# A change to a kernel

A Trainium2 kernel in Tile for eight cores. Each change is traced through the code before it is run; then its result is given, and at the end why.

## The inputs

From the reference program:

~~~python
D_MODEL = 1024
BATCH = 1
SEQ = 256
DEPTH = 1
GRID_W = 64
CTX_LEN = 256
D_MIX = D_MODEL
D_FOURIER = D_MIX // 4
FOURIER_GROUPS = 4
D_FG = D_FOURIER // FOURIER_GROUPS
HEAD_DIM = 64
NA_HEADS = (D_MIX // 2) // HEAD_DIM
D_NA = NA_HEADS * HEAD_DIM
D_CONV = D_MIX - D_FOURIER - D_NA
CONV_WIDTH = 3
D_IN_PROJ = D_FOURIER + 3 * D_NA + 3 * D_CONV
NA_KH = 8
NA_KW = 16
NA_QB = 16
NA_KB = 32
N_GROUPS = 4
EXPERTS_PER_GROUP = 8
N_EXPERTS = N_GROUPS * EXPERTS_PER_GROUP
TOP_K = 2
D_EXPERT = 512
EPS = 1e-6
NEG_INF = -1e30
kernel_name = "hybrid_fourier_natten_shortconv_hmoe_dit"
_drawn_inputs = setup_float32
def setup_float32(seed: int = 0) -> dict:
    key = jax.random.key(0)
    ks = jax.random.split(key, 24)
    d = D_MODEL
    nrm = lambda k, shape, s: jax.random.normal(k, shape, jnp.float32) * s
    return {
        "x": nrm(ks[0], (BATCH, SEQ, d), 1.0),
        "c": nrm(ks[1], (BATCH, d), 1.0),
        "ctx": nrm(ks[2], (BATCH, CTX_LEN, d), 1.0),
        "c_ctx": nrm(ks[3], (d,), 1.0),
        "w_ada": nrm(ks[4], (DEPTH, d, 6 * d), 0.5 * d ** -0.5),
        "b_ada": nrm(ks[5], (DEPTH, 6 * d), 0.02),
        "norm1": 1.0 + nrm(ks[6], (DEPTH, d), 0.05),
        "norm2": 1.0 + nrm(ks[7], (DEPTH, d), 0.05),
        "w_in": nrm(ks[8], (DEPTH, d, D_IN_PROJ), d ** -0.5),
        "w_fourier": nrm(ks[9], (DEPTH, D_FOURIER, D_FOURIER), D_FOURIER ** -0.5),
        "w_conv": nrm(ks[10], (DEPTH, CONV_WIDTH, D_CONV), CONV_WIDTH ** -0.5),
        "rpb": nrm(ks[11], (DEPTH, NA_HEADS, 2 * NA_KH - 1, 2 * NA_KW - 1), 0.1),
        "w_out": nrm(ks[12], (DEPTH, D_MIX, d), D_MIX ** -0.5),
        "w_rg": nrm(ks[13], (DEPTH, d, N_GROUPS), d ** -0.5),
        "b_rg": nrm(ks[14], (DEPTH, N_GROUPS), 0.01),
        "w_re": nrm(ks[15], (DEPTH, d, N_EXPERTS), d ** -0.5),
        "b_re": nrm(ks[16], (DEPTH, N_EXPERTS), 0.01),
        "w_gate": nrm(ks[17], (DEPTH, N_EXPERTS, d, D_EXPERT), d ** -0.5),
        "w_up": nrm(ks[18], (DEPTH, N_EXPERTS, d, D_EXPERT), d ** -0.5),
        "w_down": nrm(ks[19], (DEPTH, N_EXPERTS, D_EXPERT, d), D_EXPERT ** -0.5),
        "norm_final": 1.0 + nrm(ks[20], (d,), 0.05),
    }
def setup_float32(seed=0):
    import zlib
    import numpy as np
    out = dict(_drawn_inputs(seed))
    spreads = {}
    factors = {'norm2': 2.891, 'rpb': 8.0, 'b_rg': 8.0, 'b_re': 5.854}
    for name, (base, spread) in spreads.items():
        noise = np.random.default_rng([zlib.crc32(name.encode()), seed]).standard_normal(out[name].shape)
        drawn = base * np.exp(spread * noise) if base else spread * noise
        out[name] = __import__('jax').numpy.asarray(drawn.astype(out[name].dtype))
    for name, factor in factors.items():
        out[name] = (out[name] * factor).astype(out[name].dtype)
    return out
def setup_inputs():
    return {k: jnp.asarray(v).astype(jnp.bfloat16) for k, v in setup_float32(0).items()}
~~~

## The kernel

This version passes the check below. Parts that the changes do not touch are left out, as marked.

~~~python
import math
import ml_dtypes
import numpy as np
import concourse.bass as bass
import concourse.tile as tile
from concourse import mybir
F = mybir.dt.float32
R = mybir.dt.float32r
I32 = mybir.dt.int32
B = mybir.dt.bfloat16
H = mybir.dt.float16
A = mybir.ActivationFunctionType
Op = mybir.AluOpType
AX = mybir.AxisListType
ET = mybir.EngineType
GROUPS = [list(range(8))]
EPS = 1e-6
CAP = 32
INFLIGHT = 4
EXPSET = "natural_log_exp_and_others"
def input_shard_spec():
    all8 = ("core_a", "core_b", "hbm")
    return {
        "c": (None, all8),
        "c_ctx": (all8,),
        "w_ada": (None, all8, None),
        "w_gate": (None, all8, None, None),
        "w_up": (None, all8, None, None),
        "w_down": (None, all8, None, None),
    }
def _tables():
# ... lines 32 to 39 left out
    start = np.clip(qc - 8, 0, 48)
    valid = (kc[None, :] >= start[:, None]) & (kc[None, :] < start[:, None] + 16)
    vm = valid.astype(np.float64)
    iota = np.tile(np.arange(1.0, CAP + 1.0), (128, 1))
    lims = np.tile(CAP * np.arange(1.0, 8.0), (128, 1))
# ... lines 45 to 58 left out
    tabs = np.concatenate([dft, cs4.reshape(128, 256)], 1)
    return small, tabs.astype(np.float16)
def kernel(tc, ins, outs):
    nc = tc.nc
# ... lines 63 to 68 left out
    V, S, G, PE, SY = nc.vector, nc.scalar, nc.gpsimd, nc.tensor, nc.sync
    with tc.sbuf_pool(name="sb", bufs=1) as sb, tc.psum_pool(name="ps", bufs=4) as pp, tc.manual_schedule(engines={ET.PE, ET.Activation, ET.DVE, ET.SP}):
        share = {'xt': 'g0', 'xg': 'g0', 'ct': 'g1', 'wir': 'g2', 'wi': 'g3', 'xall': 'g3', 'wada': 'g4', 'evA': 'g4', 'xm': 'g5', 'evB': 'g5', 'jk': 'g7', 'pt': 'g7', 'G0': 'g7', 'wA': 'g8', 'yo': 'g8', 'wB': 'g9', 'lga': 'g10', 'pr0': 'g12', 'pr1': 'g13', 'hh': 'g14', 'gbt': 'g15', 'chp': 'g16', 'c3': 'g17', 'pkA': 'g18', 'pkB': 'g19', 'stw': 'g19', 'qT': 'g20', 'Gr': 'g20', 'vtok': 'g21', 'x1q': 'g21', 'dgh': 'g22', 'xsT': 'g22', 'dgl': 'g23', 'x1': 'g23', 'kT': 'g24', 'fdup': 'g28', 'xat': 'g28', 'vT': 'g26', 'wfo': 'g29', 'xa': 'g29', 'fT': 'g31', 'lgp': 'g31', 'si': 'g12', 'he': 'g14', 'heT': 'g15', 'xgx': 'g0', 'G0x': 'g7', 'Grx': 'g20', 'stwx': 'g21', 'six': 'g12', 'hex': 'g25', 'heTx': 'g24', 'g2b': 'g4', 'sel': 'g5', 'x1s': 'g26', 'yin': 'g9', 'fin': 'g2', 'ysl0': 'g16', 'ysl768': 'g17', 'yslx': 'g1', 'ysl512': 'g26', 'x2n': 'g18', 'x2q': 'g23', 'pk': 'g22', 'blkf': 'g13'}
        def T(shape, dt, name):
            return sb.tile(shape, dt, name=name, tag=share.get(name, name))
        turn, default = [0], [None]
        def PS(name, shape=(128, 512), dt=F, tag=None):
            turn[0] += 1
            return pp.tile(list(shape), dt, name=name, tag=tag or default[0] or ("pa", "pb")[turn[0] % 2])
        S.preload_act_table_set(EXPSET)
        c2 = T([128, 2], B, "c2")
        S.dma_start(out=c2[:, 0:1], in_=ins["c"][0].unsqueeze(1), allow_slow_non_contiguous=True)
        S.dma_start(out=c2[:, 1:2], in_=ins["c_ctx"][:].unsqueeze(1), allow_slow_non_contiguous=True)
        small = T([128, 487], B, "small")
        S.dma_start(out=small[:], in_=small_d[:])
# ... lines 84 to 99 left out
        for base, n in ((256, 64), (2048, 32), (768, 64), (1280, 64), (0, 32), (1792, 32), (2304, 32)):
            wi_cols.append((o, n, base))
            o += n
        def load_wi(i):
            o, n, base = wi_cols[i]
            SY.dma_start(out=wi[:, :, o:o + n], in_=wi_src[:, :, bass.ds(pid * n + base, n)])
        def load_x(dst, nm):
            src = ins[nm][0].rearrange("(t p) d -> p t d", p=128)
            for t in range(2):
                SY.dma_start(out=dst[:, t], in_=src[:, t])
        load_x(xt, "x")
        load_x(ct, "ctx")
# ... lines 112 to 131 left out
        for j in range(4):
            for e in range(4):
                for w, name in ((wg, "w_gate"), (wu, "w_up")):
                    src = ins[name][0, e].rearrange("(k p) f -> p k f", p=128)
                    pieces.append((w[:, e, 2 * j:2 * j + 2, :], src[:, 2 * j:2 * j + 2, :]))
        for d0, d1 in ((0, 512), (512, 768), (768, 1024)):
            for m0 in (0, 2):
                for e in range(4):
                    src = ins["w_down"][0, e].rearrange("(m p) d -> p m d", p=128)
                    sl = (slice(None), slice(m0, m0 + 2), slice(d0, d1))
                    pieces.append((wd[:, e][sl], src[sl]))
        dmas = []
        def after(inst, other, why):
            tc.add_manual_dep(inst.ins, other.ins.name, mybir.DependencyInfo(mybir.DependencyClass.Sync, mybir.DependencyReason.DATA), reason=why)
        def order(inst, other):
            tc.add_manual_dep(inst.ins, other.ins.name, mybir.DependencyInfo(mybir.DependencyClass.NoSync, mybir.DependencyReason.DATA), reason="order")
        for j, (dst, src) in enumerate(pieces):
            d = SY.dma_start(out=dst, in_=src)
            depth = INFLIGHT if j < len(pieces) - 16 else 2 * INFLIGHT
            after(d, dmas[j - depth], "pace") if j >= depth else None
            dmas.append(d)
        ones_f = T([128, 16], F, "ones_f")
        V.memset(ones_f[:], 1.0)
        ones_r = T([128, 2], R, "ones_r")
        V.tensor_copy(ones_r[:], ones_f[:, 0:2])
        ones_b = T([128, 128], B, "ones_b")
        V.memset(ones_b[:], 1.0)
        eps = T([128, 1], F, "eps")
        V.memset(eps[:], EPS)
        chp = T([96, 258], R, "chp")
        V.tensor_scalar(out=chp[64:96, 0:258:257], in0=ones_f[64:96, 0:2], scalar1=0.0, scalar2=None, op0=Op.mult)
        probe = T([128, 1], F, "probe")
        V.tensor_copy(probe[:], ones_f[:, bass.ds(pidv, 1)])
        def warm(n):
            b = PS("warm")
            for i in range(n):
                PE.matmul(b[:], ones_b[:], ones_b[:, 0:1].to_broadcast([128, 512]), start=(i == 0), stop=(i == n - 1))
        ce = T([128, 2], F, "ce")
        S.activation(ce[:], c2[:], A.Exp, scale=-1.0)
        V.tensor_scalar(out=ce[:], in0=ce[:], scalar1=1.0, scalar2=None, op0=Op.add)
        V.reciprocal(ce[:], ce[:])
        csb = T([128, 2, 2], B, "csb")
        V.tensor_tensor(out=csb[:, :, 0], in0=ce[:], in1=c2[:], op=Op.mult)
# ... lines 175 to 182 left out
        mga = T([128, 8, 32], F, "mga")
        with tc.collective(replica_groups=GROUPS, shared_outs=[mga[:]], sems=1, stream="s1") as cc:
            (r,) = cc.sems
            cc.remote_dma_broadcast_einops(mga[:], pma[:], remote_sem=r, repeat="R p f -> S p R f")
# ... lines 187 to 196 left out
        for d in late:
            after(d, last_pma, "late")
        ident_f = T([128, 128], F, "ident_f")
        V.tensor_copy(ident_f[:], ident)
# ... lines 201 to 208 left out
        dgl = T([128, 4, 128], B, "dgl")
        def sq_s(t, src):
            S.activation(jk[:, 0], src, A.Square, scale=1.0 / 32, accum_out=ss[:, t:t + 1])
        def inv_rms(v):
            sl = slice(2 * v, 2 * v + 2)
            S.activation(rstd[:, sl], ss[:, sl], A.Ln, bias=eps[:])
            S.activation(rstd[:, sl], rstd[:, sl], A.Exp, scale=-0.5)
        def diag(t):
            V.tensor_scalar(out=dgh[:, t], in0=ident_f[:], scalar1=rstd[:, t:t + 1], scalar2=None, op0=Op.mult)
            V.scalar_tensor_tensor(out=dgl[:, t], in0=ident_f[:], scalar=rstd[:, t:t + 1], in1=dgh[:, t], op0=Op.mult, op1=Op.subtract)
        psT = []
        def transposes(v, src):
            for j in range(4):
                b = PS("psT")
                psT.append(b)
                for k in range(2):
                    for t in range(2):
                        dst = b[:, 256 * k + 128 * t:256 * k + 128 * t + 128]
                        w = src[:, t, 128 * (2 * j + k):128 * (2 * j + k) + 128]
                        PE.matmul(dst, w, dgh[:, 2 * v + t], start=True, stop=False)
                        PE.matmul(dst, w, dgl[:, 2 * v + t], start=False, stop=True)
        mda = T([128, 16, 2], F, "mda")
        a1 = T([128, 8, 2], F, "a1")
        xm = T([128, 8, 512], R, "xm")
        wir = T([128, 8, 320], R, "wir")
        def modx(v, k, eng):
            src = psT[4 * v + k // 2][:, 256 * (k % 2):256 * (k % 2) + 256]
            dst = xm[:, k, 256 * v:256 * v + 256]
            if eng == 0:
                V.tensor_scalar(out=dst, in0=src, scalar1=a1[:, k, v:v + 1], scalar2=mda[:, k, v:v + 1], op0=Op.mult, op1=Op.add)
            else:
                S.activation(dst, src, A.Identity, scale=a1[:, k, v:v + 1], bias=mda[:, k, v:v + 1])
        def conv_w(i, eng):
            o, n, _ = wi_cols[i]
            return eng(wir[:, :, o:o + n], wi[:, :, o:o + n])
        sq_s(0, xt[:, 0])
        V.scalar_tensor_tensor(out=jk[:, 1], in0=xt[:, 1], scalar=1.0 / 1024, in1=xt[:, 1], op0=Op.mult, op1=Op.mult, accum_out=ss[:, 1:2])
        inv_rms(0)
        diag(0)
        diag(1)
        vec = T([128, 64], F, "vec")
        V.tensor_copy(vec[:], psv[:])
        V.tensor_scalar(out=vec[:, 8:16], in0=vec[:, 8:16], scalar1=1.0, scalar2=None, op0=Op.add)
        transposes(0, xt)
        sq_s(2, ct[:, 0])
# ... lines 254 to 258 left out
        V.tensor_reduce(out=mda[:].rearrange("p m v -> p (m v)"), in_=mga[:].rearrange("p r c -> p c r"), axis=AX.X, op=Op.add)
        V.tensor_tensor(out=mda[:], in0=mda[:], in1=vec[:, 0:16].unsqueeze(2).to_broadcast([128, 16, 2]), op=Op.add)
        V.tensor_tensor(out=a1[:], in0=mda[:, 8:16], in1=vec[:, 48:56].unsqueeze(2).to_broadcast([128, 8, 2]), op=Op.mult)
# ... lines 262 to 282 left out
        for v in range(2):
            for k in range(8):
                PE.matmul(p2[:, 256 * v:256 * v + 256], wir[:, k, 96:224], xm[:, k, 256 * v:256 * v + 256], start=(k == 0 and v == 0), stop=(k == 7 and v == 1), skip_group_check=True)
        for k in range(8):
            PE.matmul(p3[0:96, 0:256], wir[:, k, 224:320], xm[:, k, 0:256], start=(k == 0), stop=(k == 7))
        S.activation(qT[:], p1[0:64, 0:256], A.Copy, scale=0.125)
        S.copy(kT[:, 0:256], p2[0:64, 0:256])
        V.tensor_copy(kT[:, 256:512], p2[0:64, 256:512])
        S.copy(vT[64:128], p2[64:128])
        idr = T([128, 128], R, "idr")
        G.tensor_copy(idr[:], ident)
        i2r = T([32, 128], R, "i2r")
        i32 = ident[0:32, 0:32].unsqueeze(1).to_broadcast([32, 2, 32])
        G.tensor_copy(i2r[:, 0:64].rearrange("p (a q) -> p a q", a=2), i32)
        G.tensor_scalar(out=i2r[:, 64:128].rearrange("p (a q) -> p a q", a=2), in0=i32, scalar1=-1.0, scalar2=None, op0=Op.mult)
        vadd = T([128, 64], B, "vadd")
        G.tensor_scalar(out=vadd[:], in0=vmask, scalar1=-1.0, scalar2=1e30, op0=Op.add, op1=Op.mult)
# ... lines 300 to 324 left out
        for t in range(2):
            PE.matmul(pss[t][:, 0:256], perm, bias[:, 2 - 2 * t:6 - 2 * t, :].rearrange("p r c -> p (r c)"), start=True, stop=False, skip_group_check=True)
            PE.matmul(pss[t][:, 0:256], qT[:, 128 * t:128 * t + 128], kT[:, 0:256], start=False, stop=False, skip_group_check=True)
            PE.matmul(pss[t][:, 256:512], qT[:, 128 * t:128 * t + 128], kT[:, 256:512], start=False, stop=True, skip_group_check=True)
            mx.append(T([128, 1], F, f"mx{t}"))
            sm.append(T([128, 1], F, f"sm{t}"))
            pr.append(T([128, 512], R, f"pr{t}"))
            dgr.append(T([128, 128], R, f"dgr{t}"))
        S.copy(hh[64:96], p3[64:96, 0:256])
        S.activation(gbt[0:32], p3[32:64, 0:256], A.Copy, scale=0.125)
        V.tensor_copy(fT[:], p3[0:32, 0:256])
        psvv = PS("psvv")
# ... lines 337 to 339 left out
        for h in range(2):
            PE.matmul(psfe[:, 64 * h:64 * h + 64], fT[:, 0:128], i2r[:, 0:64], start=True, stop=False)
            PE.matmul(psfe[:, 64 * h:64 * h + 64], fT[:, 128:256], i2r[:, 64 * h:64 * h + 64], start=False, stop=True)
        psm2 = PS("psm2")
        for m in range(32):
# ... lines 345 to 347 left out
        for t in range(2):
            V.tensor_reduce(out=mx[t][:], in_=pss[t][:], axis=AX.X, op=Op.max, negate=True)
            S.activation(pr[t][:], pss[t][:], A.Exp, bias=mx[t][:], accum_out=sm[t][:])
        wcf = T([96, 3], F, "wcf")
        wdg = T([96, 3, 32], R, "wdg")
        order(G.tensor_copy(wcf[64:96], wcv[64:96]), bias_done)
        for w in range(3):
            wdg_done = G.tensor_scalar(out=wdg[64:96, w], in0=ident[64:96, 64:96], scalar1=wcf[64:96, w:w + 1], scalar2=None, op0=Op.mult)
        pkA = T([96, 256], H, "pkA")
        V.tensor_tensor(out=chp[64:96, 1:257], in0=p1[64:96, 0:256], in1=hh[64:96], op=Op.mult)
        for t in range(2):
            V.reciprocal(sm[t][:], sm[t][:])
            V.tensor_scalar(out=dgr[t][:], in0=ident_f[:], scalar1=sm[t][:], scalar2=None, op0=Op.mult)
        pmb = T([128, 40], F, "pmb")
        V.tensor_reduce(out=pmb[:], in_=psm2[:, 0:80].rearrange("p (a h) -> p a h", h=2), axis=AX.X, op=Op.add)
        mgb = T([128, 8, 40], F, "mgb")
        with tc.collective(replica_groups=GROUPS, shared_outs=[mgb[:]], sems=1, stream="s3") as cc:
            (r,) = cc.sems
            cc.remote_dma_broadcast_einops(mgb[:], pmb[:], remote_sem=r, repeat="R p f -> S p R f")
# ... lines 367 to 369 left out
        fdup = T([128, 128], R, "fdup")
        S.copy(fdup[:], psfe[:, 0:128])
        pt = T([128, 4, 256], R, "pt")
        psp = [PS("psp"), PS("psp")]
        psf = PS("psf")
        pso = PS("pso")
        for t in range(2):
# ... lines 377 to 379 left out
            V.tensor_copy(pt[:, 0:2, 128 * t:128 * t + 128], psp[t][:, 0:256].rearrange("p (k q) -> p k q", k=2))
            S.copy(pt[:, 2:4, 128 * t:128 * t + 128], psp[t][:, 256:512].rearrange("p (k q) -> p k q", k=2))
        pcv = PS("pcv")
        for w in range(3):
            PE.matmul(pcv[0:32, 0:256], wdg[64:96, w], chp[64:96, w:w + 256], start=(w == 0), stop=(w == 2))
        psfv = psf[:].rearrange("p (h w n) -> p w n h", h=2, w=2)
        S.copy(pkA[0:32].rearrange("p (n h) -> p n h", h=2), psfv[0:32, 0])
        S.copy(pkA[32:64].rearrange("p (n h) -> p n h", h=2), psfv[32:64, 1])
        for t in range(2):
            for kt in range(4):
                PE.matmul(pso[0:64, 128 * t:128 * t + 128], vtok[:, kt, :], pt[:, kt, 128 * t:128 * t + 128], start=(kt == 0), stop=(kt == 3))
        V.tensor_tensor(out=pkA[64:96], in0=pcv[0:32, 0:256], in1=gbt[0:32], op=Op.mult)
        evA = T([96, 8, 256], H, "evA")
        with tc.collective(replica_groups=GROUPS, shared_outs=[evA[:]], sems=1, stream="s4") as cc:
            (r,) = cc.sems
            cc.remote_dma_broadcast_einops(evA[:], pkA[:], remote_sem=r, repeat="R p f -> S p R f")
# ... lines 396 to 398 left out
        evB = T([64, 8, 256], H, "evB")
        with tc.collective(replica_groups=GROUPS, shared_outs=[evB[:]], sems=1, stream="s2") as cc:
            (r,) = cc.sems
            cc.remote_dma_broadcast_einops(evB[:], pkB[:], remote_sem=r, repeat="R p f -> S p R f")
# ... lines 403 to 407 left out
        wfT = T([128, 2, 2, 128], B, "wfT")
        S.copy(wfT[:].rearrange("p a b j -> p (a b) j"), psw[:])
        psw2 = PS("psw2")
        for a in range(2):
            for b in range(2):
                PE.matmul(psw2[:, 128 * a:128 * a + 128], wfT[:, a, b, :], wo_f[:, b, :], start=(b == 0), stop=(b == 1))
        wfo = T([128, 256], R, "wfo")
        S.copy(wfo[:], psw2[:, 0:256])
        wA = T([96, 8, 128], H, "wA")
        wAv = wA[0:64].rearrange("p (t r) d -> p r t d", t=2)
        for j in range(2):
            psw3 = PS("psw3")
            for i in range(2):
                PE.matmul(psw3[0:64, 256 * i:256 * i + 256], cs4[:, 64 * (2 * j + i):64 * (2 * j + i) + 64], wfo[:], start=True, stop=True)
            S.copy(wAv[:, 2 * j:2 * j + 2], psw3[0:64].rearrange("p (r t d) -> p r t d", r=2, t=2))
        wB = T([64, 8, 128], H, "wB")
        order(G.tensor_scalar(out=wA[64:96], in0=wo_c[64:96], scalar1=8.0, scalar2=None, op0=Op.mult), wdg_done)
        order(G.tensor_copy(wB[:], wo_a[:]), wdg_done)
        xs = T([128, 2, 128], B, "xs")
# ... lines 427 to 430 left out
        xsT = T([128, 256], F, "xsT")
        S.copy(xsT[:], psx[:].rearrange("p t q -> p (t q)"))
        mdb = T([128, 40], F, "mdb")
        V.tensor_reduce(out=mdb[:], in_=mgb[:].rearrange("p r c -> p c r"), axis=AX.X, op=Op.add)
        V.tensor_tensor(out=mdb[:, 0:32], in0=mdb[:, 0:32], in1=vec[:, 16:48], op=Op.add)
        V.tensor_tensor(out=mdb[:, 32:40], in0=mdb[:, 32:40], in1=bsp[:], op=Op.add)
# ... lines 437 to 442 left out
        V.tensor_scalar(out=a2[:], in0=own[:, 2:3], scalar1=1.0, scalar2=own[:, 4:5], op0=Op.add, op1=Op.mult)
        wra = T([128, 36], F, "wra")
        V.tensor_scalar(out=wra[:], in0=wro[:], scalar1=a2[:], scalar2=None, op0=Op.mult)
        shl = T([128, 2, 8], B, "shl")
        V.tensor_copy(shl[:, 0], mdb[:, 32:40])
        V.tensor_tensor(out=shl[:, 1], in0=mdb[:, 32:40], in1=shl[:, 0], op=Op.subtract)
        psh = PS("psh")
        for h in range(2):
            for k in range(8):
                for o, w in ((0, wrg), (4, wre)):
                    n = w.shape[2]
                    PE.matmul(psh[:, o:o + n], shl[:, h, k:k + 1].to_broadcast([128, 128]), w[:, k, :], start=(k == 0 and h == 0 and o == 0), stop=False, skip_group_check=True)
        PE.matmul(psh[:, 0:36], ones_b[0:1, :], brt[:], start=False, stop=True, skip_group_check=True)
        base = T([128, 36], F, "base")
        S.copy(base[:], psh[:, 0:36])
        warm(9)
        psmx = PS("psmx")
        for r8 in range(8):
            PE.matmul(psmx[:, 0:256], wA[:, r8, :], evA[:, r8, :], start=(r8 == 0), stop=False)
        for r8 in range(8):
            PE.matmul(psmx[:, 0:256], wB[:, r8, :], evB[:, r8, :], start=False, stop=(r8 == 7))
        x1 = T([128, 256], F, "x1")
        V.scalar_tensor_tensor(out=x1[:], in0=psmx[:, 0:256], scalar=g1, in1=xsT[:], op0=Op.mult, op1=Op.add)
        x1q = T([128, 256], R, "x1q")
        S.activation(x1q[:], x1[:], A.Square, scale=1.0 / 32)
        xa = T([128, 256], B, "xa")
        V.tensor_scalar(out=xa[:], in0=x1[:], scalar1=a2[:], scalar2=None, op0=Op.mult)
        psl = PS("psl")
        for t in range(2):
            PE.matmul(psl[:, 64 * t:64 * t + 36], x1[:, 128 * t:128 * t + 128], wra[:], start=True, stop=True)
        for t in range(2):
            PE.matmul(psl[:, 64 * t + 36:64 * t + 38], x1q[:, 128 * t:128 * t + 128], ones_r[:, 0:2], start=True, stop=True)
        lgp = T([128, 74], F, "lgp")
        V.tensor_copy(lgp[:].rearrange("p (t c) -> p t c", t=2), psl[:, 0:128].rearrange("p (t c) -> p t c", t=2)[:, :, 0:37])
        lga = T([128, 8, 74], F, "lga")
        with tc.collective(replica_groups=GROUPS, shared_outs=[lga[:]], sems=1, stream="s5") as cc:
            (r,) = cc.sems
            cc.remote_dma_broadcast_einops(lga[:], lgp[:], remote_sem=r, repeat="R p f -> S p R f")
            cc.wait_inc(r, 16, acquire=[lga[:]])
        psa = PS("psa", (128, 2, 128), B)
        for t in range(2):
            PE.transpose(psa[:, t, :], xa[:, 128 * t:128 * t + 128], ident)
        xat = T([128, 256], B, "xat")
        S.copy(xat[:], psa[:].rearrange("p t d -> p (t d)"))
        xall = T([128, 8, 256], B, "xall")
        with tc.collective(replica_groups=GROUPS, shared_outs=[xall[:]], sems=1, stream="s6") as cc:
            (r,) = cc.sems
            cc.remote_dma_broadcast_einops(xall[:], xat[:], remote_sem=r, repeat="R p f -> S p R f")
            cc.wait_inc(r, 16, acquire=[xall[:]])
        g2s = T([128, 2, 8], B, "g2s")
        V.tensor_copy(g2s[:, 0], mdb[:, 24:32])
        V.tensor_tensor(out=g2s[:, 1], in0=mdb[:, 24:32], in1=g2s[:, 0], op=Op.subtract)
        g2b = T([128, 1024], F, "g2b")
        for j in range(2):
            psg2 = PS("psg2")
            for i in range(4):
                for h in range(2):
                    PE.matmul(psg2[:, 128 * i:128 * i + 128], g2s[:, h, 4 * j + i:4 * j + i + 1].to_broadcast([128, 128]), ident, start=(h == 0), stop=(h == 1))
            S.copy(g2b[:, 512 * j:512 * j + 512], psg2[:])
        sel = T([128, 1024], B, "sel")
        G.memset(sel[:], 0.0)
        sel_done = G.tensor_copy(sel[:, bass.ds(pidg * 128, 128)], ident)
        nfb = T([128, 256], B, "nfb")
        for q in range(4):
            tail = (G.dma_start(out=nfb[32 * q:32 * q + 32], in_=ins["norm_final"][256 * q:256 * q + 256].unsqueeze(0).to_broadcast([32, 256])))
            order(tail, sel_done)
        mod4 = T([128, 32], F, "mod4")
        V.tensor_reduce(out=mod4[:], in_=ident.rearrange("p (c q) -> p q c", c=4), axis=AX.X, op=Op.add)
        blk = T([128, 4], F, "blk")
        V.tensor_reduce(out=blk[:], in_=ident.rearrange("p (e q) -> p e q", e=4), axis=AX.X, op=Op.add)
        blkf = T([128, 128], F, "blkf")
        V.tensor_copy(blkf[:].rearrange("p (c q) -> p c q", c=4), mod4[:].unsqueeze(1).to_broadcast([128, 4, 32]))
        mod16 = T([128, 16], F, "mod16")
        V.tensor_reduce(out=mod16[:], in_=ident.rearrange("p (r a) -> p a r", r=8), axis=AX.X, op=Op.add)
        sums = T([128, 2, 32], B, "sums")
        V.memset(sums[:], 0.0)
        for h in range(2):
            V.tensor_copy(sums[:, h, 16 * h:16 * h + 16], mod16[:])
        x1s = T([128, 2, 256], B, "x1s")
        V.tensor_copy(x1s[:, 0].rearrange("p (h s a) -> p s h a", h=2, s=8), x1[:].rearrange("p (s h a) -> p s h a", s=8, h=2))
        V.tensor_tensor(out=x1s[:, 1].rearrange("p (h s a) -> p s h a", h=2, s=8), in0=x1[:].rearrange("p (s h a) -> p s h a", s=8, h=2), in1=x1s[:, 0].rearrange("p (h s a) -> p s h a", h=2, s=8), op=Op.subtract)
        psq = [PS(f"psq{j}", tag="pb") for j in range(4)]
        default[0] = "pa"
        for c in range(4):
            for h in range(2):
                for i in range(2):
                    PE.matmul(psq[c][:, 256 * h:256 * h + 256], x1s[:, i, 128 * h:128 * h + 128], sel[:, 256 * c:256 * c + 256], start=(h == 0 and i == 0), stop=False, skip_group_check=True)
        L = T([128, 2, 37], F, "L")
        V.tensor_reduce(out=L[:].rearrange("p t c -> p (t c)"), in_=lga[:].rearrange("p r c -> p c r"), axis=AX.X, op=Op.add)
        rs2 = T([128, 2], F, "rs2")
        S.activation(rs2[:], L[:, :, 36], A.Ln, bias=eps[:])
        S.activation(rs2[:], rs2[:], A.Exp, scale=-0.5)
        lg = T([128, 2, 36], F, "lg")
        gm = T([128, 2], F, "gm")
        gs = T([128, 2], F, "gs")
        gk = T([128, 2, 4], F, "gk")
        em = T([128, 2, 32], F, "em")
        t8 = T([128, 2, 8], F, "t8")
        dd = T([128, 2, 9], F, "dd")
        for t in range(2):
            V.scalar_tensor_tensor(out=lg[:, t], in0=L[:, t, 0:36], scalar=rs2[:, t:t + 1], in1=base[:], op0=Op.mult, op1=Op.add)
        V.tensor_reduce(out=gm[:], in_=lg[:, :, 0:4], axis=AX.X, op=Op.max)
        V.tensor_tensor(out=dd[:, :, 0:4], in0=lg[:, :, 0:4], in1=gm[:].unsqueeze(2).to_broadcast([128, 2, 4]), op=Op.subtract)
        V.tensor_scalar(out=gk[:], in0=dd[:, :, 0:4], scalar1=0.0, scalar2=-1e30, op0=Op.is_lt, op1=Op.mult)
        V.tensor_tensor(out=em[:].rearrange("p t (g e) -> p t g e", g=4), in0=lg[:, :, 4:36].rearrange("p t (g e) -> p t g e", g=4), in1=gk[:].unsqueeze(3).to_broadcast([128, 2, 4, 8]), op=Op.add)
        for t in range(2):
            V.max(out=t8[:, t], in_=em[:, t])
        msk = T([128, 2, 4], B, "msk")
        eml = em[:, :, bass.ds(pidv * 4, 4)]
        V.tensor_tensor(out=msk[:], in0=eml, in1=t8[:, :, 1:2].to_broadcast([128, 2, 4]), op=Op.is_ge)
        warm(10)
        psn = PS("psn")
        PE.matmul(psn[:, 0:4], upper, msk[:, 0], start=True, stop=True)
        PE.matmul(psn[:, 4:8], upper, msk[:, 1], start=True, stop=False)
        PE.matmul(psn[:, 4:8], ones_b[:], msk[:, 0], start=False, stop=True)
        for t in range(2):
            PE.matmul(psn[0:1, 8:12], ones_b[:, 0:1], msk[:, t], start=(t == 0), stop=(t == 1))
        V.tensor_tensor(out=dd[:, :, 4:8], in0=eml, in1=t8[:, :, 0:1].to_broadcast([128, 2, 4]), op=Op.subtract)
        V.tensor_tensor(out=dd[:, :, 8:9], in0=t8[:, :, 1:2], in1=t8[:, :, 0:1], op=Op.subtract)
        ex = T([128, 2, 9], F, "ex")
        S.activation(ex[:], dd[:], A.Exp)
        S.preload_act_table_set("silu_and_others")
        pos = T([128, 2, 4], F, "pos")
        V.scalar_tensor_tensor(out=pos[:], in0=psn[:, 0:8].rearrange("p (t e) -> p t e", t=2), scalar=1.0, in1=msk[:], op0=Op.add, op1=Op.mult)
        w1 = T([128, 2], F, "w1")
        cmb = T([128, 2, 4], B, "cmb")
        def onehots():
            G0 = T([128, 2, 4, CAP], B, "G0")
            Gr = T([128, 2, 4, CAP], B, "Gr")
            V.tensor_tensor(out=G0[:].rearrange("p t e s -> p (t e) s"), in0=iota.unsqueeze(1).to_broadcast([128, 8, CAP]), in1=pos[:].rearrange("p t e -> p (t e)").unsqueeze(2).to_broadcast([128, 8, CAP]), op=Op.is_equal)
            V.tensor_tensor(out=Gr[:].rearrange("p t e s -> p t (e s)"), in0=G0[:].rearrange("p t e s -> p t (e s)"), in1=rs2[:].unsqueeze(2).to_broadcast([128, 2, 4 * CAP]), op=Op.mult)
            return G0, Gr
        def gather(Gr):
            xg = T([128, 8, 128], B, "xg")
            for kk in range(2):
                psx2 = PS("psx2", tag="pa")
                for j in range(4):
                    for t in range(2):
                        PE.matmul(psx2[:, 128 * j:128 * j + 128], xall[:, 4 * kk + j, 128 * t:128 * t + 128], Gr[:, t].rearrange("p e s -> p (e s)"), start=(t == 0), stop=(t == 1))
                n = 4 - 2 * kk
                V.tensor_tensor(out=xg[:, 4 * kk:4 * kk + n, :], in0=psx2[:, 0:128 * n].rearrange("p (k s) -> p k s", k=n), in1=sh2[:, 4 * kk:4 * kk + n].unsqueeze(2).to_broadcast([128, n, 128]), op=Op.add)
                for j in range(n, 4):
                    S.activation(xg[:, 4 * kk + j, :], psx2[:, 128 * j:128 * j + 128], A.Identity, bias=sh2[:, 4 * kk + j:4 * kk + j + 1])
            return xg
        def slots(G0):
            psg = PS("psg", (128, 2, 128), B, tag="pa")
            psws = PS("psws", tag="pa")
            for t in range(2):
                PE.transpose(psg[:, t, :], G0[:, t].rearrange("p e s -> p (e s)"), ident)
            for t in range(2):
                PE.matmul(psws[:, 0:4], G0[:, t].rearrange("p e s -> p (e s)"), cmb[:, t], start=(t == 0), stop=(t == 1))
            stw = T([128, 256], B, "stw")
            S.copy(stw[:].rearrange("p (h s a) -> p s h a", h=2, s=8), psg[:].rearrange("p t (s h a) -> p (t s) h a", h=2, a=16))
            wsl = T([128, 1], F, "wsl")
            wsj = T([128, 4], F, "wsj")
            V.scalar_tensor_tensor(out=wsj[:], in0=psws[:, 0:4], scalar=1.0, in1=blk[:], op0=Op.mult, op1=Op.mult, accum_out=wsl[:])
            return stw, wsl
        def gate_up(xg):
            psG, psU = PS("psG", tag="pa"), PS("psU", tag="pa")
            for k in range(8):
                for e in range(4):
                    for ps_, w in ((psG, wg), (psU, wu)):
                        PE.matmul(ps_[CAP * e:CAP * e + CAP, :], xg[:, k, CAP * e:CAP * e + CAP], w[:, e, k, :], start=(k == 0), stop=(k == 7), skip_group_check=True)
            return psG, psU
        def hidden(psG, psU, wsl):
            si = T([128, 512], F, "si")
            S.activation(si[:], psG[:], A.Silu)
            he = T([128, 512], B, "he")
            V.scalar_tensor_tensor(out=he[:], in0=si[:], scalar=wsl[:], in1=psU[:], op0=Op.mult, op1=Op.mult)
            return he
        def transposed(he):
            psh_ = PS("pshT", (128, 4, 128), B, tag="pa")
            for m in range(4):
                PE.transpose(psh_[:, m, :], he[:, 128 * m:128 * m + 128], ident)
            heT = T([128, 4, 128], B, "heT")
            V.tensor_copy(heT[:].rearrange("p m s -> p (m s)"), psh_[:].rearrange("p m s -> p (m s)"))
            return heT
        def down(psy, heT, d0, d1, m):
            for e in range(4):
                PE.matmul(psy[CAP * e:CAP * e + CAP, 0:d1 - d0], heT[:, m, CAP * e:CAP * e + CAP], wd[:, e, m, d0:d1], start=(m == 0), stop=(m == 3), skip_group_check=True)
        def scatter(psy, stw, d0, d1):
            ysl = T([128, d1 - d0], B, f"ysl{d0}")
            V.tensor_tensor(out=ysl[:], in0=psy[:, 0:d1 - d0], in1=g2b[:, d0:d1], op=Op.mult)
            for c in range(d0 // 256, d1 // 256):
                for h in range(2):
                    PE.matmul(psq[c][:, 256 * h:256 * h + 256], stw[:, 128 * h:128 * h + 128], ysl[:, 256 * c - d0:256 * c - d0 + 256], start=False, stop=True, skip_group_check=True)
            for c in range(d0 // 256, d1 // 256):
                S.copy(yo[:, 512 * c:512 * c + 256], psq[c][:, 0:256])
                V.tensor_copy(yo[:, 512 * c + 256:512 * c + 512], psq[c][:, 256:512])
        G0, Gr = onehots()
        nmax = T([1, 1], F, "nmax")
        V.tensor_reduce(out=nmax[:], in_=psn[0:1, 8:12], axis=AX.X, op=Op.max)
        warm(4)
        xg = gather(Gr)
        V.tensor_reduce(out=gs[:], in_=ex[:, :, 0:4], axis=AX.X, op=Op.add)
        V.scalar_tensor_tensor(out=w1[:], in0=ex[:, :, 8], scalar=1.0, in1=gs[:], op0=Op.add, op1=Op.mult)
        V.reciprocal(w1[:], w1[:])
        for t in range(2):
            V.scalar_tensor_tensor(out=cmb[:, t], in0=ex[:, t, 4:8], scalar=w1[:, t:t + 1], in1=msk[:, t], op0=Op.mult, op1=Op.mult)
        stw, wsl = slots(G0)
        nge = T([1, 7], F, "nge")
        V.tensor_scalar(out=nge[:], in0=lims, scalar1=nmax[:], scalar2=None, op0=Op.is_lt)
        nrd = T([1, 1], F, "nrd")
        V.tensor_reduce(out=nrd[:], in_=nge[:], axis=AX.X, op=Op.add)
        nri = T([1, 1], I32, "nri")
        V.tensor_copy(nri[:], nrd[:])
        psG, psU = gate_up(xg)
        he = hidden(psG, psU, wsl)
        nr = nc.values_load(nri[0:1, 0:1], engines=mybir.ALL_ENGINES, min_val=0, max_val=7)
        with tc.If(nr > 0):
            with tc.For_i(0, nr, 1):
                V.tensor_scalar(out=pos[:], in0=pos[:], scalar1=-float(CAP), scalar2=None, op0=Op.add)
                with tc.For_i(0, 4, 1) as e:
                    own_e = bass.ds(e, 1)
                    G0x = T([128, 2, CAP], B, "G0x")
                    Grx = T([128, 2, CAP], B, "Grx")
                    V.tensor_tensor(out=G0x[:], in0=iota.unsqueeze(1).to_broadcast([128, 2, CAP]), in1=pos[:, :, own_e].to_broadcast([128, 2, CAP]), op=Op.is_equal)
                    V.tensor_tensor(out=Grx[:], in0=G0x[:], in1=rs2[:].unsqueeze(2).to_broadcast([128, 2, CAP]), op=Op.mult)
                    psx2 = PS("psx2x", tag="pa")
                    for k in range(8):
                        for t in range(2):
                            PE.matmul(psx2[:, CAP * k:CAP * k + CAP], xall[:, k, 128 * t:128 * t + 128], Grx[:, t], start=(t == 0), stop=(t == 1))
                    xgx = T([128, 8, CAP], B, "xgx")
                    V.tensor_tensor(out=xgx[:], in0=psx2[:, 0:8 * CAP].rearrange("p (k s) -> p k s", k=8), in1=sh2.unsqueeze(2).to_broadcast([128, 8, CAP]), op=Op.add)
                    psg = PS("psgx", (128, 2, 128), B, tag="pa")
                    psws = PS("pswsx", tag="pa")
                    for t in range(2):
                        PE.transpose(psg[0:CAP, t, :], G0x[:, t], ident)
                    for t in range(2):
                        PE.matmul(psws[0:CAP, 0:1], G0x[:, t], cmb[:, t, own_e], start=(t == 0), stop=(t == 1))
                    stwx = T([CAP, 256], B, "stwx")
                    S.copy(stwx[:].rearrange("p (h s a) -> p s h a", h=2, s=8), psg[0:CAP].rearrange("p t (s h a) -> p (t s) h a", h=2, a=16))
                    wslx = T([CAP, 1], F, "wslx")
                    V.tensor_copy(wslx[:], psws[0:CAP, 0:1])
                    psG, psU = PS("psGx", tag="pa"), PS("psUx", tag="pa")
                    for k in range(8):
                        for ps_, w in ((psG, wg), (psU, wu)):
                            PE.matmul(ps_[0:CAP, :], xgx[:, k, :], w[:, own_e, k, :].rearrange("p o f -> p (o f)"), start=(k == 0), stop=(k == 7))
                    six = T([CAP, 512], F, "six")
                    S.activation(six[:], psG[0:CAP], A.Silu)
                    hex_ = T([CAP, 512], B, "hex")
                    V.scalar_tensor_tensor(out=hex_[:], in0=six[:], scalar=wslx[:], in1=psU[0:CAP], op0=Op.mult, op1=Op.mult)
                    psh_ = PS("pshTx", (128, 4, CAP), B, tag="pa")
                    for m in range(4):
                        PE.transpose(psh_[:, m, :], hex_[:, 128 * m:128 * m + 128], ident[0:CAP, 0:CAP])
                    heTx = T([128, 4, CAP], B, "heTx")
                    V.tensor_copy(heTx[:], psh_[:])
                    yslx = T([CAP, 1024], B, "yslx")
                    for dh in range(2):
                        psy = PS("psyx", tag="pa")
                        for m in range(4):
                            PE.matmul(psy[0:CAP, :], heTx[:, m, :], wd[:, own_e, m, 512 * dh:512 * dh + 512].rearrange("p o f -> p (o f)"), start=(m == 0), stop=(m == 3))
                        V.tensor_tensor(out=yslx[:, 512 * dh:512 * dh + 512], in0=psy[0:CAP, :], in1=g2b[0:CAP, 512 * dh:512 * dh + 512], op=Op.mult)
                    for c in range(4):
                        for h in range(2):
                            PE.matmul(psq[c][:, 256 * h:256 * h + 256], stwx[:, 128 * h:128 * h + 128], yslx[:, 256 * c:256 * c + 256], start=False, stop=False, skip_group_check=True)
        S.preload_act_table_set(EXPSET)
        heT = transposed(he)
        yo = T([128, 2048], B, "yo")
        for d0, d1 in ((0, 512), (512, 768), (768, 1024)):
            psy = PS(f"psy{d0}")
            for m in range(4):
                down(psy, heT, d0, d1, m)
            scatter(psy, stw, d0, d1)
        yin = T([128, 2048], B, "yin")
        with tc.collective(replica_groups=GROUPS, shared_outs=[yin[:]], sems=3, stream="s7") as cc:
            cuts = ((0, 1024), (1024, 1536), (1536, 2048))
            for r, (c0, c1) in zip(cc.sems, cuts):
                cc.remote_dma_broadcast_einops(yin[:, c0:c1], yo[:, c0:c1], remote_sem=r, rearrange="R (S a) f -> S (R a) f")
            for r, (c0, c1) in zip(cc.sems, cuts):
                cc.wait_inc(r, 16, acquire=[yin[:, c0:c1]])
        psyy = PS("psyy", tag="pa")
        for c in range(4):
            for h in range(2):
                PE.matmul(psyy[32 * c:32 * c + 32, 0:256], sums[:, h], yin[:, 512 * c + 256 * h:512 * c + 256 * h + 256], start=(h == 0), stop=(h == 1), skip_group_check=True)
        x2q = T([128, 256], B, "x2q")
        xss = T([128, 1], F, "xss")
        S.activation(x2q[:], psyy[:, 0:256], A.Square, scale=1.0 / 32, accum_out=xss[:])
        x2n = T([128, 256], F, "x2n")
        V.tensor_tensor(out=x2n[:], in0=psyy[:, 0:256], in1=nfb[:], op=Op.mult)
        psz = PS("psz", tag="pa")
        PE.matmul(psz[:, 0:1], blkf[:], xss[:], start=True, stop=True)
        fs = T([128, 1], F, "fs")
        S.activation(fs[:], psz[:, 0:1], A.Ln, bias=eps[:])
        S.activation(fs[:], fs[:], A.Exp, scale=-0.5)
        pk = T([128, 256], B, "pk")
        V.tensor_scalar(out=pk[:], in0=x2n[:], scalar1=fs[:], scalar2=None, op0=Op.mult)
        fin = T([128, 8, 256], B, "fin")
        with tc.collective(replica_groups=GROUPS, shared_outs=[fin[:]], sems=4, stream="s8") as cc:
            for c in range(4):
                cc.remote_dma_broadcast_einops(fin[32 * c:32 * c + 32], pk[32 * c:32 * c + 32], remote_sem=cc.sems[c], repeat="R p f -> S p R f")
            for c in range(4):
                cc.wait_inc(cc.sems[c], 16, acquire=[fin[32 * c:32 * c + 32]])
        ov = outs[0][0].rearrange("(r q) (c d) -> c q r d", q=32, c=4)
        for c in range(4):
            (SY if c % 2 == 0 else S).dma_start(out=ov[c], in_=fin[32 * c:32 * c + 32])
~~~

## The check

Each version is built for the chip and then run in the instruction-level simulator with its race detector on. The run must end, and the outputs must be finite and agree with the reference within bounds. A version can fail by a data race, a semaphore race, a deadlock, NaN or inf, wrong values, a read of memory that it has not written, or a refusal by the build. The simulator fills memory that was never written with NaN and refuses most reads of bytes that still belong to an earlier tile. Tile gives a tile its slot at its first write; tiles of one tag take their slots in the order in which the code first writes them, while other ready work may be reordered; a deadlock over slots is found when the kernel is built.

## Change 1, to the kernel above

~~~diff
--- before.py
+++ after.py
@@ -510,7 +510,9 @@
         V.tensor_reduce(out=mod4[:], in_=ident.rearrange("p (c q) -> p q c", c=4), axis=AX.X, op=Op.add)
         blk = T([128, 4], F, "blk")
         V.tensor_reduce(out=blk[:], in_=ident.rearrange("p (e q) -> p e q", e=4), axis=AX.X, op=Op.add)
-        blkf = T([128, 128], F, "blkf")
+        xss = T([128, 2], R, "xss")
+        V.tensor_scalar(out=xss[:], in0=ones_f[:, 0:2], scalar1=0.0, scalar2=None, op0=Op.mult)
+        blkf = T([128, 128], R, "blkf")
         V.tensor_copy(blkf[:].rearrange("p (c q) -> p c q", c=4), mod4[:].unsqueeze(1).to_broadcast([128, 4, 32]))
         mod16 = T([128, 16], F, "mod16")
         V.tensor_reduce(out=mod16[:], in_=ident.rearrange("p (r a) -> p a r", r=8), axis=AX.X, op=Op.add)
@@ -523,10 +525,12 @@
         V.tensor_tensor(out=x1s[:, 1].rearrange("p (h s a) -> p s h a", h=2, s=8), in0=x1[:].rearrange("p (s h a) -> p s h a", s=8, h=2), in1=x1s[:, 0].rearrange("p (h s a) -> p s h a", h=2, s=8), op=Op.subtract)
         psq = [PS(f"psq{j}", tag="pb") for j in range(4)]
         default[0] = "pa"
-        for c in range(4):
+        def sums_of(c, h, n=1):
+            return psq[2 * (c // 2) + h][:, 256 * (c % 2):256 * (c % 2) + 256 * n]
+        for c in (0, 2):
             for h in range(2):
                 for i in range(2):
-                    PE.matmul(psq[c][:, 256 * h:256 * h + 256], x1s[:, i, 128 * h:128 * h + 128], sel[:, 256 * c:256 * c + 256], start=(h == 0 and i == 0), stop=False, skip_group_check=True)
+                    PE.matmul(sums_of(c, h, 2), x1s[:, i, 128 * h:128 * h + 128], sel[:, 256 * c:256 * c + 512], start=(i == 0), stop=False, skip_group_check=True)
         L = T([128, 2, 37], F, "L")
         V.tensor_reduce(out=L[:].rearrange("p t c -> p (t c)"), in_=lga[:].rearrange("p r c -> p c r"), axis=AX.X, op=Op.add)
         rs2 = T([128, 2], F, "rs2")
@@ -623,12 +627,12 @@
         def scatter(psy, stw, d0, d1):
             ysl = T([128, d1 - d0], B, f"ysl{d0}")
             V.tensor_tensor(out=ysl[:], in0=psy[:, 0:d1 - d0], in1=g2b[:, d0:d1], op=Op.mult)
-            for c in range(d0 // 256, d1 // 256):
-                for h in range(2):
-                    PE.matmul(psq[c][:, 256 * h:256 * h + 256], stw[:, 128 * h:128 * h + 128], ysl[:, 256 * c - d0:256 * c - d0 + 256], start=False, stop=True, skip_group_check=True)
-            for c in range(d0 // 256, d1 // 256):
-                S.copy(yo[:, 512 * c:512 * c + 256], psq[c][:, 0:256])
-                V.tensor_copy(yo[:, 512 * c + 256:512 * c + 512], psq[c][:, 256:512])
+            c, n = d0 // 256, (d1 - d0) // 256
+            for h in range(2):
+                PE.matmul(sums_of(c, h, n), stw[:, 128 * h:128 * h + 128], ysl[:], start=False, stop=True, skip_group_check=True)
+            for h in range(2):
+                dst = yo[:, 512 * c:512 * (c + n)].rearrange("p (c h f) -> p c h f", c=n, h=2)[:, :, h, :]
+                (S.copy, V.tensor_copy)[h](dst, sums_of(c, h, n).rearrange("p (c f) -> p c f", c=n))
         G0, Gr = onehots()
         nmax = T([1, 1], F, "nmax")
         V.tensor_reduce(out=nmax[:], in_=psn[0:1, 8:12], axis=AX.X, op=Op.max)
@@ -693,9 +697,9 @@
                         for m in range(4):
                             PE.matmul(psy[0:CAP, :], heTx[:, m, :], wd[:, own_e, m, 512 * dh:512 * dh + 512].rearrange("p o f -> p (o f)"), start=(m == 0), stop=(m == 3))
                         V.tensor_tensor(out=yslx[:, 512 * dh:512 * dh + 512], in0=psy[0:CAP, :], in1=g2b[0:CAP, 512 * dh:512 * dh + 512], op=Op.mult)
-                    for c in range(4):
+                    for c in (0, 2):
                         for h in range(2):
-                            PE.matmul(psq[c][:, 256 * h:256 * h + 256], stwx[:, 128 * h:128 * h + 128], yslx[:, 256 * c:256 * c + 256], start=False, stop=False, skip_group_check=True)
+                            PE.matmul(sums_of(c, h, 2), stwx[:, 128 * h:128 * h + 128], yslx[:, 256 * c:256 * c + 512], start=False, stop=False, skip_group_check=True)
         S.preload_act_table_set(EXPSET)
         heT = transposed(he)
         yo = T([128, 2048], B, "yo")
@@ -709,6 +713,8 @@
             cuts = ((0, 1024), (1024, 1536), (1536, 2048))
             for r, (c0, c1) in zip(cc.sems, cuts):
                 cc.remote_dma_broadcast_einops(yin[:, c0:c1], yo[:, c0:c1], remote_sem=r, rearrange="R (S a) f -> S (R a) f")
+                if c0 == 0:
+                    after(cc.last_trigger, dmas[-4], "pace")
             for r, (c0, c1) in zip(cc.sems, cuts):
                 cc.wait_inc(r, 16, acquire=[yin[:, c0:c1]])
         psyy = PS("psyy", tag="pa")
@@ -716,12 +722,12 @@
             for h in range(2):
                 PE.matmul(psyy[32 * c:32 * c + 32, 0:256], sums[:, h], yin[:, 512 * c + 256 * h:512 * c + 256 * h + 256], start=(h == 0), stop=(h == 1), skip_group_check=True)
         x2q = T([128, 256], B, "x2q")
-        xss = T([128, 1], F, "xss")
-        S.activation(x2q[:], psyy[:, 0:256], A.Square, scale=1.0 / 32, accum_out=xss[:])
+        with nc.allow_low_precision(reason="operand of the cross-partition sum"):
+            S.activation(x2q[:], psyy[:, 0:256], A.Square, scale=1.0 / 32, accum_out=xss[:, 0:1])
         x2n = T([128, 256], F, "x2n")
         V.tensor_tensor(out=x2n[:], in0=psyy[:, 0:256], in1=nfb[:], op=Op.mult)
         psz = PS("psz", tag="pa")
-        PE.matmul(psz[:, 0:1], blkf[:], xss[:], start=True, stop=True)
+        PE.matmul(psz[:, 0:2], blkf[:], xss[:], start=True, stop=True)
         fs = T([128, 1], F, "fs")
         S.activation(fs[:], psz[:, 0:1], A.Ln, bias=eps[:])
         S.activation(fs[:], fs[:], A.Exp, scale=-0.5)
~~~

### Trace

1. The diff, hunk by hunk.
   - Hunk 1: `xss` becomes a [128, 2] `R` tile, zeroed early by VectorE. `blkf` (tag g13) becomes `R`.
   - Hunk 2: new `sums_of(c, h, n)` indexes `psq`. The seeding matmuls run over c in (0, 2), 512 columns wide.
   - Hunk 3: `scatter` makes one matmul per h, and one strided copy per h into `yo`.
   - Hunk 4: the overflow loop accumulates 512 wide through `sums_of`.
   - Hunk 5: the first trigger of stream s7 gets a dependency on `dmas[-4]`.
   - Hunk 6: the Square accumulates into `xss[:, 0:1]`, and the `psz` matmul covers two columns.

2. What does `sums_of` map to? The bank is `2 * (c // 2) + h`, and the columns start at `256 * (c % 2)`. Chunk 0 sits at columns 0:256 of psq0 (h=0) and psq1 (h=1). Chunk 1 sits at 256:512 of the same two banks. Chunks 2 and 3 occupy psq2 and psq3 likewise. The eight (c, h) pairs land in eight distinct half banks. With n=2 and c=0 or 2 the slice is 0:512, exactly one 2 KiB bank of fp32. No call uses n=2 with odd c.

3. Seeding. For c=0, h=0: i=0 writes psq0[0:512] with `start=True`, and i=1 adds. For c=0, h=1 the target is psq1, with its own start. For c=2 they are psq2 and psq3, with `sel[:, 512:1024]`. Could one start erase another group's bits? A start clears the bits of its whole bank, and each bank now has exactly one start, its first matmul, covering all 512 columns. The old form needed `h == 0 and i == 0` because two h shared a bank; here `start=(i == 0)` is the matching condition. The `sel` columns 256c..256c+512 line up with chunks c and c+1. Operands are 128x128 bf16 stationary and 128x512 bf16 moving, within the 512 limit.

4. Scatter, first trip (0, 512): c=0, n=2. `ysl` is [128, 512], and `sums_of(0, h, 2)` is 512 wide, so the shapes agree. Copies: `yo[:, 0:1024]` viewed as c=2, h=2, f=256; for h=0 it is columns 0:256 and 512:768, for h=1 columns 256:512 and 768:1024. The source view (c f) gives chunk 0 then chunk 1. The old layout was 512c + 256h, so this is the same layout, and `yin[:, 512 * c + 256 * h: ...]` still reads what it expects.

5. Middle trip (512, 768): c=2, n=1, psq2/psq3[0:256], `ysl` 256 wide, `yo[:, 1024:1536]`. Last trip (768, 1024): c=3, n=1, psq2/psq3[256:512], `yo[:, 1536:2048]`. All of `yo` is written, and each transfer cut matches one trip.

6. Is there a bank collision between trips two and three? ScalarE reads psq2[0:256] while the PE later writes psq2[256:512], the same bank and quadrants. The Trainium skill's PSUM page says any two engines on one bank and quadrant collide even at disjoint columns. Both accesses lie within one tile, and Tile serialises same-bank pairs of different engines within a tensor. The trace order is matmul, copy, then the next trip's matmul, so the PE waits for the copy. That copy depends only on earlier PE work, so no cycle forms. It costs overlap, not correctness. In trip three the VectorE copy reads psq3 and ScalarE reads psq2, different banks.

7. Does `stop=True` on half a bank followed by `start=False` on the other half lose data? The stop flag has no effect on the bits. Columns 256:512 keep their set bits from the seed, so the matmul adds. `skip_group_check=True` remains on each call, and no start comes between.

8. Overflow loop. `stwx[:, 128h:...]` is 32x128, and `yslx[:, 256c:256c+512]` is 32x512 into `sums_of(c, h, 2)`. For c=0 the reads are 0:512, for c=2 they are 512:1024. This matches the seeded chunks; both slices are fully written by the two `dh` trips. If the loop is skipped, the banks keep the seed.

9. Hunk 5: could the trigger wait for ever? Pieces end with m0=2 of (768, 1024), e=0..3, so `dmas[-4]` is the e=0 load of that block. It depends on pace predecessors and possibly on `last_pma`, all earlier than the expert phase. Nothing in it waits on stream s7. The e=0 `down` matmul for m=2 of the last trip needs that same load anyway, so every core completes it. The wait is a local DMA completion, and remote cores only see a later arrival. Other triggers of s7 queued behind it are merely delayed. The name `cc.last_trigger` is used only here in the printed lines. The lines that define `last_pma` are left out, so its existence is not shown by printed text; its use with `after` requires a similar object.

10. `xss`: who writes column 1 before `PE.matmul(psz[:, 0:2], blkf[:], xss[:], ...)`? `V.tensor_scalar(out=xss[:], in0=ones_f[:, 0:2], scalar1=0.0, ...)` writes both columns. `ones_f` is [128, 16], has its own tag, and is fully memset, so it is still intact. ScalarE then rewrites column 0; the write-after-write and the later read are tracked on the tile. The tag `xss` belongs to no other tile, so no slot deadlock comes from its earlier first write. Is the accumulator overwritten or added to the zero? Zero makes either result the same.

11. Operand legality. Both `blkf` and `xss` are `R` with producers that write `R`: VectorE copy, VectorE scalar, ScalarE accumulator. The mix of types in one matmul is avoided. The moving width is 2, as with `ones_r[:, 0:2]`, used with `x1q`. The accumulator into `R` is under `allow_low_precision`. The mean-square values are rounded before a sum of four terms; blkf holds exact 0/1. The resulting relative error is small beside the bf16 rounding of `pk`.

12. `blkf` in g13 follows `pr1` as before, and its size is unchanged at 512 bytes. `psz[:, 0:1]` is read and columns 0:2 are written. Space changes by 4 bytes per partition for `xss`.

13. Weighing. The index mapping, the bits and the layout close. The riskiest new access is the PE write to psq2[256:512] near ScalarE's read of psq2[0:256], closed by both being in one `psq` tile under tracked order, `sums_of(c, h, n)`. The remaining doubt is builder acceptance of `cc.last_trigger` and of the `R` accumulator output. The forecast is that the version passes.

Verdict before the run: it passes the check (chance of passing: 85 in 100).

### Result

The version passed the check.

## Why change 1 passed

A near version read memory that it had not written, or went out of bounds:

~~~text
concourse.bass_interp.WorkerFailure: Worker process crashed during simulation: 2 (exit code 1), 4 (exit code 1), 5 (exit code 1), 6 (exit code 1), 7 (exit code 1), 8 (exit code 1)
Worker 2 raised RuntimeError: Attempt to read data for sbuf tensor yo_1132 (id: 145) accessed memory that's potentially conflicting with
- wA_634 (line 73, id: 82)
(The other workers' errors are in this exception's `raised`, and on stderr.)
~~~

From that version to this one (the hunks that bear on the fault; 4 others are left out):

~~~diff
--- before.py
+++ after.py
@@ -624,10 +628,10 @@
             ysl = T([128, d1 - d0], B, f"ysl{d0}")
             V.tensor_tensor(out=ysl[:], in0=psy[:, 0:d1 - d0], in1=g2b[:, d0:d1], op=Op.mult)
-            for c in range(d0 // 256, d1 // 256):
-                for h in range(2):
-                    PE.matmul(psq[c][:, 256 * h:256 * h + 256], stw[:, 128 * h:128 * h + 128], ysl[:, 256 * c - d0:256 * c - d0 + 256], start=False, stop=True, skip_group_check=True)
-            for c in range(d0 // 256, d1 // 256):
-                S.copy(yo[:, 512 * c:512 * c + 256], psq[c][:, 0:256])
-                V.tensor_copy(yo2[:], psq[c][:, 256:512])
+            c, n = d0 // 256, (d1 - d0) // 256
+            for h in range(2):
+                PE.matmul(sums_of(c, h, n), stw[:, 128 * h:128 * h + 128], ysl[:], start=False, stop=True, skip_group_check=True)
+            for h in range(2):
+                dst = yo[:, 512 * c:512 * (c + n)].rearrange("p (c h f) -> p c h f", c=n, h=2)[:, :, h, :]
+                (S.copy, V.tensor_copy)[h](dst, sums_of(c, h, n).rearrange("p (c f) -> p c f", c=n))
         G0, Gr = onehots()
         nmax = T([1, 1], F, "nmax")
@@ -694,11 +698,10 @@
                             PE.matmul(psy[0:CAP, :], heTx[:, m, :], wd[:, own_e, m, 512 * dh:512 * dh + 512].rearrange("p o f -> p (o f)"), start=(m == 0), stop=(m == 3))
                         V.tensor_tensor(out=yslx[:, 512 * dh:512 * dh + 512], in0=psy[0:CAP, :], in1=g2b[0:CAP, 512 * dh:512 * dh + 512], op=Op.mult)
-                    for c in range(4):
+                    for c in (0, 2):
                         for h in range(2):
-                            PE.matmul(psq[c][:, 256 * h:256 * h + 256], stwx[:, 128 * h:128 * h + 128], yslx[:, 256 * c:256 * c + 256], start=False, stop=False, skip_group_check=True)
+                            PE.matmul(sums_of(c, h, 2), stwx[:, 128 * h:128 * h + 128], yslx[:, 256 * c:256 * c + 512], start=False, stop=False, skip_group_check=True)
         S.preload_act_table_set(EXPSET)
         heT = transposed(he)
         yo = T([128, 2048], B, "yo")
-        yo2 = sb.tile([128, 256], B, name="yo2")
         for d0, d1 in ((0, 512), (512, 768), (768, 1024)):
             psy = PS(f"psy{d0}")
~~~

The easiest place to break is coverage of `yo`. It shares tag `g8` with `wA`, and the s7 sends read all 2048 of its columns. `scatter` now fills it through a strided view, `rearrange("p (c h f) -> p c h f", c=n, h=2)[:, :, h, :]`, with `(S.copy, V.tensor_copy)[h]`. In the first trip h=0 fills 0:256 and 512:768, and h=1 fills 256:512 and 768:1024. The next trips fill 1024:1536 and 1536:2048, so every cut is complete before its send.

In the near version `V.tensor_copy(yo2[:], psq[c][:, 256:512])` sent the second halves to `yo2`, leaving columns 512c+256 to 512c+511 of `yo` unwritten. `wA` is 8 x 128 fp16 values, 2048 bytes per partition. Assuming both start at the slot's base, it lies under columns 0:1024. The message names exactly that pair: a read of `yo` over bytes of `wA`. The send of `yo[:, 0:1024]` is likely the reader. The deciding rule, that bytes still belonging to an earlier tile may not be read, comes from the simulator's check.

The regrouped sums hold too. `sums_of` gives each `psq` bank one h and two chunks, and its first matmul, `start=(i == 0)`, covers all 512 columns. By the skill's PSUM page, that start clears only its own bank's bits, and later `start=False` matmuls add.

On a chip. No chip run of this version is shown, and a pass in the simulator leaves that open.

The trace in hindsight. The forecast was right. Steps 4 and 5 decided it: they enumerate the strided destinations and conclude "All of `yo` is written", which is just what the near version lacked, though neither step mentions that `g8` leaves `wA` beneath. Steps 2, 3 and 7 close the bank mapping. Step 12 is false in "Space changes by 4 bytes per partition for `xss`": the data grows from 4 to 8 bytes, but with padding to 32 bytes per partition the slot grows by 0. The result settles step 13's doubts: `cc.last_trigger` and the `R` accumulator output under `allow_low_precision` were accepted. Step 9 left `last_pma`, defined in omitted lines, open.

To carry over. When copies into a tile that reuses another tile's slot are regrouped into strided views, list the columns each trip writes and compare their union with the columns sent afterwards.
